# A change to a kernel

A Trainium2 kernel in Tile for eight cores. Each change is traced through the code before it is run; then its result is given, and at the end why.

## The inputs

From the reference program:

~~~python
D_MODEL = 1024
BATCH = 1
SEQ = 256
DEPTH = 2
HEAD_DIM = 64
A_HEADS = 8
B_HEADS = 4
C_HEADS = 4
A_WIDTH = A_HEADS * HEAD_DIM
B_WIDTH = B_HEADS * HEAD_DIM
C_WIDTH = C_HEADS * HEAD_DIM
MIX_WIDTH = A_WIDTH + B_WIDTH + C_WIDTH
MOBA_BLOCK = 256
MOBA_TOPK = 3
MOBA_QCHUNK = 128
RET_CHUNK = 256
MLSTM_CHUNK = 128
PAD_MULT = 256
CONV_K = 4
RMS_EPS = 1e-6
HEAD_NORM_EPS = 1e-5
ROPE_BASE = 10000.0
SPLIT_SIZES = [A_WIDTH] * 4 + [B_WIDTH] * 4 + [C_WIDTH] * 5 + [C_HEADS, C_HEADS]
N_IN = sum(SPLIT_SIZES)
kernel_name = "hymba_style_moba_retention_mlstm_trunk"
_drawn_inputs = setup_float32
def setup_float32(seed: int = 0) -> dict:
    key = jax.random.key(0)
    ks = jax.random.split(key, 12)
    f32 = jnp.float32
    x = jax.random.normal(ks[0], (BATCH, SEQ, D_MODEL), f32)
    norm_w = 1.0 + 0.02 * jax.random.normal(ks[1], (DEPTH, D_MODEL), f32)
    w_in = jax.random.normal(ks[2], (DEPTH, D_MODEL, N_IN), f32) * D_MODEL ** -0.5
    conv_w = jax.random.normal(ks[3], (DEPTH, CONV_K, 2 * C_WIDTH), f32) * CONV_K ** -0.5
    conv_b = 0.02 * jax.random.normal(ks[4], (DEPTH, 2 * C_WIDTH), f32)
    i_bias = 0.1 * jax.random.normal(ks[5], (DEPTH, C_HEADS), f32)
    f_bias = jnp.linspace(3.0, 6.0, C_HEADS, dtype=f32)[None, :] + 0.1 * jax.random.normal(ks[6], (DEPTH, C_HEADS), f32)
    gate_bias = jnp.concatenate([i_bias, f_bias], axis=-1)
    ret_norm_w = 1.0 + 0.02 * jax.random.normal(ks[7], (DEPTH, B_WIDTH), f32)
    mlstm_norm_w = 1.0 + 0.02 * jax.random.normal(ks[8], (DEPTH, C_WIDTH), f32)
    w_out = jax.random.normal(ks[9], (DEPTH, MIX_WIDTH, D_MODEL), f32) * MIX_WIDTH ** -0.5
    final_norm_w = 1.0 + 0.02 * jax.random.normal(ks[10], (D_MODEL,), f32)
    return {"x": x, "norm_w": norm_w, "w_in": w_in, "conv_w": conv_w, "conv_b": conv_b,
            "gate_bias": gate_bias, "ret_norm_w": ret_norm_w, "mlstm_norm_w": mlstm_norm_w,
            "w_out": w_out, "final_norm_w": final_norm_w}
def setup_float32(seed=0):
    import zlib
    import numpy as np
    out = dict(_drawn_inputs(seed))
    spreads = {}
    factors = {'conv_b': 5.166, 'ret_norm_w': 5.813, 'mlstm_norm_w': 7.318, 'final_norm_w': 2.912}
    for name, (base, spread) in spreads.items():
        noise = np.random.default_rng([zlib.crc32(name.encode()), seed]).standard_normal(out[name].shape)
        drawn = base * np.exp(spread * noise) if base else spread * noise
        out[name] = __import__('jax').numpy.asarray(drawn.astype(out[name].dtype))
    for name, factor in factors.items():
        out[name] = (out[name] * factor).astype(out[name].dtype)
    return out
def setup_inputs():
    return {k: jnp.asarray(v).astype(jnp.bfloat16) for k, v in setup_float32(0).items()}
~~~

## The kernel

This version passes the check below.

~~~python
import math
import numpy as np
import concourse.bass as bass
from concourse import mybir
BF = mybir.dt.bfloat16
F32 = mybir.dt.float32
ALU = mybir.AluOpType
ACTF = mybir.ActivationFunctionType
AX = mybir.AxisListType
GROUPS = [list(range(8))]
NEG = -1.0e30
def input_shard_spec():
    eight = ("core_a", "core_b", "hbm")
    return {"w_out": (None, None, eight), "final_norm_w": (eight,)}
def _tables():
    cb = np.zeros((8, 128, 512), np.float32)
    fl = np.zeros((8, 128, 12), np.float32)
    theta = 1.0 / (10000.0 ** np.linspace(0.0, 1.0, 32))
    ang = np.arange(256)[None, :] * theta[:, None]
    cos, sin = np.cos(ang), np.sin(ang)
    cos64 = np.concatenate([cos, cos], 0)
    sin64 = np.concatenate([sin, -sin], 0)
    for r in range(8):
        slope = 2.0 ** (-(r + 1))
        fl[r, 64, 8:12] = (-slope, 0.0, 0.0, 1.0)
        fl[r, 65, 8:12] = (0.0, 1.0, slope, 0.0)
        if r < 4:
            cb[r, :, 0:256] = np.concatenate([cos64, cos64], 0)
            cb[r, :, 256:512] = np.concatenate([sin64, sin64], 0)
            fl[r, :, 1] = 1.0
            fl[r, :, 3] = 20.0
            fl[r, :, 7] = math.log(2.0 ** (5.0 + r) - 1.0)
        else:
            fl[r, :, 0] = 1.0
            fl[r, :, 2] = 0.5
            fl[r, :, 5] = 2.0
    return cb, fl
def kernel(tc, ins, outs):
    import ml_dtypes
    nc = tc.nc
    x, w_in, w_out = ins["x"], ins["w_in"], ins["w_out"]
    out = outs[0]
    V, S, G, T = nc.vector, nc.scalar, nc.gpsimd, nc.tensor
    cb_np, fl_np = _tables()
    cb_d = nc.inline_tensor(cb_np.astype(ml_dtypes.bfloat16), name="cb_tab")
    fl_d = nc.inline_tensor(fl_np, name="fl_tab")
    ENG = mybir.EngineType
    with (
        tc.sbuf_pool(name="const", bufs=1) as cp,
        tc.sbuf_pool(name="work", bufs=2) as wp,
        tc.psum_pool(name="psum", bufs=1) as pp,
        tc.manual_schedule(engines={ENG.PE, ENG.DVE, ENG.Activation, ENG.SP}),
    ):
        def bank(i, dt=F32):
            return pp.tile([128, 512 if dt == F32 else 1024], dt, name=f"bank{i}", tag=f"bank{i}")
        xs = [cp.tile([128, 1024], BF, name=f"xs{b}") for b in range(2)]
        nrow = cp.tile([16, 128], BF, name="nrow")
        crow = cp.tile([16, 128], BF, name="crow")
        fl = cp.tile([128, 12], F32, name="fl")
        gb8 = cp.tile([128, 2, 8], BF, name="gb8")
        fw = cp.tile([128, 128], BF, name="fw")
        cb = cp.tile([128, 512], BF, name="cb")
        xown = cp.tile([128, 2, 128], BF, name="xown")
        Wt = [cp.tile([128, 8, 584], BF, name=f"w{l}") for l in range(2)]
        Wo = [cp.tile([128, 8, 128], BF, name=f"wo{l}") for l in range(2)]
        wv = [w_in[l].rearrange("(k p) n -> p k n", p=128) for l in range(2)]
        wgr = [cp.tile([128, 8, 8], BF, name=f"wgr{l}") for l in range(2)]
        crowf = cp.tile([16, 512], BF, name="crowf")
        onesf = cp.tile([128, 128], F32, name="onesf")
        V.memset(onesf[:], 1.0)
        zrow = cp.tile([128, 256], F32, name="zrow")
        V.memset(zrow[:], 0.0)
        onesb = cp.tile([128, 256], BF, name="onesb")
        V.memset(onesb[:], 1.0)
        hrow = cp.tile([4, 256], BF, name="hrow")
        V.memset(crow[:], 0.0)
        identf = cp.tile([128, 128], F32, name="identf")
        G.affine_select(out=identf[:], in_=onesf[:], pattern=[[1, 128]], compare_op=ALU.is_equal, fill=0.0, base=0, channel_multiplier=-1)
        tri = cp.tile([128, 128], BF, name="tri")
        G.affine_select(out=tri[:], in_=onesb[:, 0:128], pattern=[[1, 128]], compare_op=ALU.is_ge, fill=0.0, base=0, channel_multiplier=-1)
        ntri = cp.tile([128, 128], BF, name="ntri")
        G.tensor_scalar(out=ntri[:], in0=tri[:], scalar1=-1.0, scalar2=1.0, op0=ALU.mult, op1=ALU.mult)
        nones = cp.tile([128, 128], BF, name="nones")
        V.memset(nones[:], -1.0)
        cmask = cp.tile([128, 128], BF, name="cmask")
        G.affine_select(out=cmask[:], in_=zrow[:, 0:128], pattern=[[-1, 128]], compare_op=ALU.is_ge, fill=NEG, base=0, channel_multiplier=1)
        iot = cp.tile([128, 256], F32, name="iot")
        G.iota(iot[64:66, :], pattern=[[1, 256]], base=0, channel_multiplier=0, allow_small_or_imprecise_dtypes=True)
        qkx = [cp.tile([66, 256], BF, name=f"qkx{h}") for h in range(2)]
        maskE = cp.tile([128, 128], F32, name="maskE")
        G.affine_select(out=maskE[:], in_=zrow[:, 0:128], pattern=[[1, 128]], compare_op=ALU.is_ge, fill=1.0e30, base=0, channel_multiplier=-1)
        def piece(l, c0, off, n=64):
            nc.sync.dma_start(out=Wt[l][:, :, c0:c0 + n], in_=wv[l][:, :, off if isinstance(off, slice) else bass.ds(off, n)])
        def load_wo(l):
            for h in range(2):
                nc.sync.dma_start(out=Wo[l][64 * h:64 * h + 64], in_=w_out[l, 512 * h:512 * h + 512, :].rearrange("(r p) n -> p r n", p=64))
        nc.sync.dma_start(out=nrow[:], in_=ins["norm_w"].rearrange("l (k p) -> (l k) p", p=128))
        spid = nc.sync.partition_id()
        S.dma_start(out=xs[0][:], in_=x[0, 0:128, :])
        S.dma_start(out=xs[1][:], in_=x[0, 128:256, :])
        S.preload_act_table_set("natural_log_exp_and_others")
        st = spid // 4
        ubase = nc.sync.snap(spid * 64 + st * 768 + 2048)
        piece(0, 128, ubase)
        nc.sync.dma_start(out=fl[:], in_=fl_d[bass.ds(spid, 1)].rearrange("o p n -> p (o n)"))
        nc.sync.dma_start(out=gb8[:], in_=ins["gate_bias"][:, :].unsqueeze(0).to_broadcast([128, 2, 8]))
        with nc.allow_non_contiguous_dma(reason="gate columns"):
            nc.sync.dma_start(out=wgr[0][:], in_=wv[0][:, :, 4352:4360])
        piece(0, 192, ubase + 256)
        G.dma_start(out=crowf[0:8, :], in_=ins["conv_w"].rearrange("l j c -> (l j) c"))
        G.dma_start(out=crowf[8:10, :], in_=ins["conv_b"][:, :])
        ugate = nc.sync.snap(spid * 64 + st * 1024 + 2816)
        abase = nc.sync.snap(spid * 64)
        vpid = nc.vector.partition_id()
        vc = nc.vector.snap(vpid % 4)
        vc64 = nc.vector.snap((vpid % 4) * 64)
        vn1 = nc.vector.snap(vpid + 8)
        G.dma_start(out=hrow[0:2, :], in_=ins["ret_norm_w"][:, :])
        G.dma_start(out=hrow[2:4, :], in_=ins["mlstm_norm_w"][:, :])
        nc.sync.dma_start(out=cb[:], in_=cb_d[bass.ds(spid, 1)].rearrange("o p n -> p (o n)"))
        piece(0, 0, abase)
        piece(0, 64, abase + 512)
        piece(0, 448, ubase + 512)
        piece(0, 512, ubase + 768)
        piece(0, 384, abase + 1024)
        piece(0, 320, ugate)
        piece(0, 256, abase + 1536)
        load_wo(0)
        nc.sync.dma_start(out=xown[:], in_=x[0].rearrange("(b p) d -> p b d", p=128)[:, :, bass.ds(spid * 128, 128)])
        def warm(n, cols=256):
            wps = bank(7)
            for _ in range(n):
                T.matmul(wps[:, 0:cols], lhsT=onesb[:, 0:128], rhs=onesb[:, 0:cols], start=True, stop=True)
        eps6 = cp.tile([128, 1], F32, name="eps6")
        V.memset(eps6[:], 1e-6)
        eps5 = cp.tile([128, 1], F32, name="eps5")
        V.memset(eps5[:], 1e-5)
        yU = cp.tile([128, 2, 128], F32, name="yU")
        V.memset(yU[:], 0.0)
        pexp = cp.tile([128, 2], F32, name="pexp")
        V.memset(pexp[:], -0.5)
        pbs = [cp.tile([128, 260], BF, name=f"pb{l}") for l in range(2)]
        for l in range(2):
            V.memset(pbs[l][:, 0:4], 0.0)
        vt = [cp.tile([128, 2, 130], BF, name=f"v{l}") for l in range(2)]
        identb = cp.tile([128, 128], BF, name="identb")
        V.tensor_copy(identb[:], identf[:])
        ident = identb[:]
        permb = cp.tile([128, 128], BF, name="permb")
        pv = permb[:].rearrange("p (g h c) -> p g h c", g=2, h=2)
        iv = identf[:].rearrange("p (g h c) -> p g h c", g=2, h=2)
        V.tensor_copy(pv[:, :, 0, :], iv[:, :, 1, :])
        V.tensor_copy(pv[:, :, 1, :], iv[:, :, 0, :])
        perm = permb[:]
        warm(8)
        ncp = bank(6, BF)
        T.transpose(ncp[:, 0:16], nrow[:, :], ident[0:16, 0:16])
        ncol = cp.tile([128, 16], F32, name="ncol")
        V.tensor_copy(ncol[:], ncp[:, 0:16])
        hT0 = cp.tile([128, 8, 256], BF, name="hT0")
        ss0 = cp.tile([128, 2], F32, name="ss0")
        tps = [[(bank(2, BF), 0), (bank(3, BF), 4)], [(bank(4, BF), 0), (bank(5, BF), 4), (bank(1, BF), 6)]]
        for b in range(2):
            junk = wp.tile([128, 1024], BF, name="junk")
            S.activation(junk[:], xs[b][:], ACTF.Square, accum_out=ss0[:, b:b + 1])
        def tp(b, k, n=1):
            p, k0 = [g for g in tps[b] if g[1] <= k][-1]
            return p[:, (k - k0) * 128:(k - k0 + n) * 128]
        def tposes(b):
            for k in range(8):
                T.transpose(tp(b, k), xs[b][:, k * 128:(k + 1) * 128], ident)
        def evac(b, k0, k1):
            V.tensor_tensor(out=hT0[:, k0:k1, b * 128:(b + 1) * 128], in0=tp(b, k0, k1 - k0).rearrange("p (k t) -> p k t", t=128),
                            in1=ncol[:, k0:k1].unsqueeze(2).to_broadcast([128, k1 - k0, 128]), op=ALU.mult)
        def evac_act(b, k):
            S.activation(hT0[:, k, b * 128:(b + 1) * 128], tp(b, k), ACTF.Copy, scale=ncol[:, k:k + 1])
        def wgate(l):
            V.tensor_scalar(out=Wt[l][:, :, 576:578], in0=wgr[l][:].rearrange("p k (a c) -> p k a c", a=2)[:, :, :, bass.ds(vc, 1)].rearrange("p k a c -> p k (a c)"), scalar1=fl[:, 0:1], scalar2=None, op0=ALU.mult)
        def rs_from(dst, src, eps, scale):
            S.activation(dst, src, ACTF.Ln, bias=eps[:], scale=scale)
            S.activation(dst, dst, ACTF.Exp, scale=-0.5)
        gb = cp.tile([128, 2, 2], F32, name="gb")
        dg = cp.tile([128, 2, 5, 128], BF, name="dg")
        ccol = cp.tile([128, 10], F32, name="ccol")
        cols = cp.tile([128, 16], F32, name="cols")
        nw1 = cp.tile([128, 1], F32, name="nw1")
        hwu = cp.tile([128, 2], F32, name="hwu")
        hcol = cp.tile([128, 4], F32, name="hcol")
        hsel = cp.tile([4, 128], BF, name="hsel")
        V.memset(hsel[:, 0:64], 0.0)
        tposes(0)
        evac(0, 0, 4)
        tposes(1)
        evac(0, 4, 8)
        warm(6)
        rc0 = cp.tile([128, 2], F32, name="rc0")
        evac_act(1, 6)
        S.activation(rc0[:], ss0[:], ACTF.Ln, bias=eps6[:], scale=1.0 / 1024.0)
        evac_act(1, 7)
        S.activation(rc0[:], rc0[:], ACTF.Exp, scale=-0.5)
        evac(1, 0, 4)
        wgate(0)
        evac(1, 4, 6)
        RB0 = cp.tile([128, 256], F32, name="RB0")
        tab = cp.tile([128, 2, 256], BF, name="tab")
        ccols = [ccol, cp.tile([128, 10], F32, name="ccol1")]
        def diags(l):
            if l:
                V.tensor_copy(ccols[1][:], ccol[:])
            ccol_ = ccols[l]
            for j in (4, 0, 1, 2):
                c = ccol_[:, 8 + l:9 + l] if j == 4 else ccol_[:, 4 * l + j:4 * l + j + 1]
                G.tensor_scalar(out=dg[:, l, j, :], in0=ident, scalar1=c, scalar2=1.0, op0=ALU.mult, op1=ALU.mult)
        def mktab(l):
            V.tensor_scalar(out=tab[:, l, :], in0=cb[:, 0:256], scalar1=ccol[:, 4 * l + 3:4 * l + 4], scalar2=None, op0=ALU.add)
        def consts_b():
            h2 = wp.tile([128, 2], F32, name="h2")
            G.tensor_scalar(out=hwu[:], in0=hcol[:, 0:2], scalar1=fl[:, 1:2], scalar2=0.5, op0=ALU.mult, op1=ALU.mult)
            G.tensor_scalar(out=h2[:], in0=hcol[:, 2:4], scalar1=fl[:, 0:1], scalar2=0.5, op0=ALU.mult, op1=ALU.mult)
            G.tensor_tensor(out=hwu[:], in0=hwu[:], in1=h2[:], op=ALU.add)
        def make_layer(l, hT, RB, rc):
            w = Wt[l]
            t = {}
            B2 = [128, 2, 64]
            def sb(name, shape, dt=F32):
                t[name] = wp.tile(shape, dt, name=name)
                return t[name]
            def proj(dst, c0, ks=range(8)):
                for k in ks:
                    T.matmul(dst, lhsT=w[:, k, c0:c0 + 128], rhs=hT[:, k, :], start=(k == 0), stop=(k == 7))
            def gates(b):
                t[f"gp{b}"] = bank(3 if b else 0)
                for k in range(8):
                    T.matmul(t[f"gp{b}"][:, 0:2], lhsT=hT[:, k, b * 128:(b + 1) * 128], rhs=w[:, k, 576:578], start=(k == 0), stop=(k == 7))
            def if2(b):
                if b == 0:
                    sb("if2", [128, 2, 2])
                V.scalar_tensor_tensor(out=t["if2"][:, b, :], in0=t[f"gp{b}"][:, 0:2], scalar=rc[:, b:b + 1], in1=gb[:, l, :], op0=ALU.mult, op1=ALU.add)
            def af():
                i = t["if2"]
                af = sb("af", [128, 2])
                V.scalar_tensor_tensor(out=af[:], in0=i[:, :, 1], scalar=-1.0, in1=i[:, :, 1], op0=ALU.mult, op1=ALU.max)
                S.activation(af[:], af[:], ACTF.Exp, scale=-1.0)
                S.activation(af[:], af[:], ACTF.Ln, bias=1.0)
            def set0():
                S.preload_act_table_set("exp_and_others")
            def set6():
                S.preload_act_table_set("natural_log_exp_and_others")
            def ihl():
                h = sb("ih", [128, 2, 2], BF)
                V.tensor_copy(h[:, 0, :], t["if2"][:, :, 0])
                V.tensor_tensor(out=h[:, 1, :], in0=t["if2"][:, :, 0], in1=h[:, 0, :], op=ALU.subtract)
            def lf():
                h, f = sb("lh", [128, 2, 2], BF), sb("lf", [128, 2])
                V.scalar_tensor_tensor(out=h[:, 0, :], in0=t["if2"][:, :, 1], scalar=0.0, in1=t["af"][:], op0=ALU.min, op1=ALU.subtract)
                V.scalar_tensor_tensor(out=f[:], in0=t["if2"][:, :, 1], scalar=0.0, in1=t["af"][:], op0=ALU.min, op1=ALU.subtract)
                V.tensor_tensor(out=h[:, 1, :], in0=f[:], in1=h[:, 0, :], op=ALU.subtract)
            def abi():
                t["ab"] = p = bank(4)
                for b in range(2):
                    for j in range(2):
                        T.matmul(p[:, b * 128:(b + 1) * 128], lhsT=t["ih"][:, j, b:b + 1].to_broadcast([128, 128]), rhs=ident, start=(j == 0 and b == 0), stop=False)
            def abf():
                p, h = t["ab"], t["lh"]
                for j in range(2):
                    last = j == 1
                    T.matmul(p[:, 0:128], lhsT=h[:, j, 0:1].to_broadcast([128, 128]), rhs=ntri[:], start=False, stop=False)
                    T.matmul(p[:, 128:256], lhsT=h[:, j, 0:1].to_broadcast([128, 128]), rhs=nones[:], start=False, stop=False)
                    T.matmul(p[:, 128:256], lhsT=h[:, j, 1:2].to_broadcast([128, 128]), rhs=ntri[:], start=False, stop=last)
            def fp():
                t["fp"] = p = bank(0)
                h = t["lh"]
                for j in range(2):
                    T.matmul(p[:, 0:2], lhsT=tri[:], rhs=h[:, j, :], start=(j == 0), stop=False)
                for j in range(2):
                    T.matmul(p[:, 1:2], lhsT=onesb[:, 0:128], rhs=h[:, j, 0:1], start=False, stop=(j == 1))
            def ac():
                V.tensor_tensor(out=sb("ac", [128, 2])[:], in0=t["if2"][:, :, 0], in1=t["fp"][:, 0:2], op=ALU.subtract)
            def fc():
                V.tensor_scalar(out=sb("fc", [128, 2])[:], in0=t["fp"][:, 0:2], scalar1=-1.0, scalar2=math.log(2.0), op0=ALU.mult, op1=ALU.add)
            def scan():
                V.tensor_tensor_scan(out=sb("mx", [128, 384])[:, 0:256], data0=t["ab"][:, 0:256], data1=zrow[:], initial=0.0, op0=ALU.max, op1=ALU.max)
            def mrow():
                h = sb("mh", [1, 2, 256], BF)
                S.copy(h[:, 0, :], t["mx"][0:1, 0:256])
                G.tensor_tensor(out=h[:, 1, :], in0=t["mx"][0:1, 0:256], in1=h[:, 0, :], op=ALU.subtract)
            def mp():
                t["mp"] = p = bank(7)
                for b in range(2):
                    for j in range(2):
                        T.matmul(p[:, b:b + 1], lhsT=t["mh"][:, j, b * 128:(b + 1) * 128], rhs=onesb[0:1, 0:1], start=(b == 0 and j == 0), stop=(b == 1 and j == 1))
            def masks():
                mx = t["mx"]
                V.tensor_tensor(out=mx[:, 256:384], in0=mx[:, 128:256], in1=maskE[:], op=ALU.add)
                G.tensor_tensor(out=mx[:, 0:128], in0=mx[:, 0:128], in1=maskE[:], op=ALU.add)
            def exps():
                et = sb("et", [128, 384])
                S.activation(et[:, 256:384], t["mx"][:, 256:384], ACTF.Exp, bias=t["ac"][:, 1:2], scale=-1.0)
                S.activation(et[:, 0:256], t["mx"][:, 0:256], ACTF.Exp, bias=t["ac"][:, 0:1], scale=-1.0)
            def flo():
                f = sb("flo", [128, 2])
                for b in range(2):
                    S.activation(f[:, b:b + 1], t["mp"][:, b:b + 1], ACTF.Exp, scale=-1.0, bias=t["fc"][:, b:b + 1])
            def pu(ks):
                if 0 in ks:
                    t["pu"] = bank(1)
                proj(t["pu"][:, 0:256], 128, ks)
            def pb():
                V.tensor_tensor(out=pbs[l][:, 4:260], in0=t["pu"][:, 0:256], in1=RB[:], op=ALU.mult)
            def upre():
                t["up"] = p = bank(3)
                T.matmul(p[:, 0:256], lhsT=dg[:, l, 4, :], rhs=onesb[:, 0:256], start=True, stop=False)
            def conv():
                p = t["up"]
                for j in range(3):
                    T.matmul(p[:, 0:256], lhsT=dg[:, l, j, :], rhs=pbs[l][:, 1 + j:257 + j], start=False, stop=False)
                T.matmul(p[:, 0:256], lhsT=ident, rhs=t["pc"][:], start=False, stop=False)
                T.matmul(p[:, 0:256], lhsT=perm, rhs=t["psn"][:], start=False, stop=True)
            def eu():
                S.activation(sb("eu", [128, 256])[:], t["up"][:, 0:256], ACTF.Tanh, bias=fl[:, 3:4], scale=fl[:, 2:3])
            def quku():
                V.scalar_tensor_tensor(out=sb("qu", [64, 256], BF)[:], in0=t["eu"][0:64], scalar=1.0, in1=t["up"][0:64, 0:256], op0=ALU.add, op1=ALU.mult)
                V.scalar_tensor_tensor(out=sb("ku", [64, 256], BF)[:], in0=t["eu"][64:128], scalar=1.0, in1=t["up"][64:128, 0:256], op0=ALU.add, op1=ALU.mult)
            def su():
                t["su"] = p = bank(0)
                T.matmul(p[:, 0:256], lhsT=t["ku"][:, 0:128], rhs=t["qu"][:], start=True, stop=True)
                T.matmul(p[:, 256:384], lhsT=t["ku"][:, 128:256], rhs=t["qu"][:, 128:256], start=True, stop=True)
            def pa(ks):
                if 0 in ks:
                    t["pa"] = bank(5)
                proj(t["pa"][:, 0:256], 0, ks)
            def qa():
                t["qa"] = qkx[0]
                V.scalar_tensor_tensor(out=t["qa"][0:64, :], in0=t["pa"][0:64, 0:256], scalar=0.125, in1=RB[0:64, :], op0=ALU.mult, op1=ALU.mult)
            def ka():
                t["ka"] = qkx[1]
                V.tensor_tensor(out=t["ka"][0:64, :], in0=t["pa"][64:128, 0:256], in1=RB[64:128, :], op=ALU.mult)
            def sam():
                t["sa"] = p = bank(1)
                T.matmul(p[:, 0:128], lhsT=ident, rhs=cmask[:], start=True, stop=False)
                T.matmul(p[:, 256:384], lhsT=ident, rhs=cmask[:], start=False, stop=False)
            def sa():
                p, q, k = t["sa"], t["qa"], t["ka"]
                T.matmul(p[:, 0:128], lhsT=q[:, 0:128], rhs=k[:, 0:128], start=False, stop=False)
                for i in range(2):
                    T.matmul(p[:, 128 + 128 * i:256 + 128 * i], lhsT=q[:, 128:256], rhs=k[:, 128 * i:128 * i + 128], start=False, stop=(i == 1))
            def nm():
                n = sb("nm", [128, 2])
                V.tensor_reduce(out=n[:, 0:1], in_=t["sa"][:, 0:128], axis=AX.X, op=ALU.max, negate=True)
                V.tensor_reduce(out=n[:, 1:2], in_=t["sa"][:, 128:384], axis=AX.X, op=ALU.max, negate=True)
            def pm():
                p, s = sb("pm", [128, 384], BF), sb("sm", [128, 2])
                S.activation(p[:, 0:128], t["sa"][:, 0:128], ACTF.Exp, bias=t["nm"][:, 0:1], accum_out=s[:, 0:1])
                S.activation(p[:, 128:384], t["sa"][:, 128:384], ACTF.Exp, bias=t["nm"][:, 1:2], accum_out=s[:, 1:2])
            def ptp():
                t["ptp"] = p = bank(5, BF)
                for i in range(3):
                    T.transpose(p[:, i * 128:(i + 1) * 128], t["pm"][:, i * 128:(i + 1) * 128], ident)
            def pt():
                S.copy(sb("pt", [128, 384], BF)[:], t["ptp"][:, 0:384])
            def tok(b, ks=range(8)):
                if 0 in ks:
                    t[f"tk{b}"] = bank(6 if b else 2)
                for k in ks:
                    T.matmul(t[f"tk{b}"][:, 0:192], lhsT=hT[:, k, b * 128:(b + 1) * 128], rhs=w[:, k, 384:576], start=(k == 0), stop=(k == 7))
            def tok1a():
                tok(1, range(4))
            def tok1b():
                tok(1, range(4, 8))
            def pc():
                V.tensor_tensor(out=sb("pc", [128, 256], BF)[:], in0=pbs[l][:, 4:260], in1=tab[:, l, :], op=ALU.mult)
            def psn():
                (G if l else V).tensor_tensor(out=sb("psn", [128, 256], BF)[:], in0=pbs[l][:, 4:260], in1=cb[:, 256:512], op=ALU.mult)
            def vv(b):
                S.activation(vt[l][:, b, 0:128], t[f"tk{b}"][:, 0:128], ACTF.Copy, scale=rc[:, b:b + 1])
            def vvv(b):
                V.tensor_scalar(out=vt[l][:, b, 0:128], in0=t[f"tk{b}"][:, 0:128], scalar1=rc[:, b:b + 1], scalar2=None, op0=ALU.mult)
            def arc():
                G.tensor_scalar(out=sb("arc", [128, 2])[:], in0=rc[:], scalar1=fl[:, 2:3], scalar2=1.0, op0=ALU.mult, op1=ALU.mult)
                G.tensor_scalar(out=sb("hrc", [128, 2])[:], in0=rc[:], scalar1=0.5, scalar2=1.0, op0=ALU.mult, op1=ALU.mult)
            def eo(b):
                if b == 0:
                    sb("eo", [128, 2, 64])
                S.activation(t["eo"][:, b, :], t[f"tk{b}"][:, 128:192], ACTF.Tanh, bias=fl[:, 3:4], scale=t["arc"][:, b:b + 1])
            def wm():
                V.scalar_tensor_tensor(out=sb("wm", [128, 384], BF)[:], in0=t["su"][:, 0:384], scalar=0.03125, in1=t["et"][:], op0=ALU.mult, op1=ALU.mult)
            def ou():
                t["ou"] = p = bank(4)
                m, v = t["wm"], vt[l]
                T.matmul(p[:, 0:65], lhsT=m[:, 0:128], rhs=v[:, 0, 64:129], start=True, stop=True)
                T.matmul(p[:, 66:131], lhsT=m[:, 128:256], rhs=v[:, 0, 64:129], start=True, stop=False)
                T.matmul(p[:, 66:131], lhsT=m[:, 256:384], rhs=v[:, 1, 64:129], start=False, stop=True)
            def hh1():
                ouv = t["ou"][:, 0:132].rearrange("p (b c) -> p b c", b=2)
                dd, d1 = sb("dd", [128, 2]), sb("d1", [128, 2])
                V.tensor_tensor(out=d1[:], in0=ouv[:, :, 64], in1=t["flo"][:], op=ALU.max)
                h = sb("hh", B2)
                V.scalar_tensor_tensor(out=h[:], in0=t["eo"][:], scalar=1.0, in1=ouv[:, :, 0:64], op0=ALU.add, op1=ALU.mult)
                V.scalar_tensor_tensor(out=dd[:], in0=ouv[:, :, 64], scalar=-1.0, in1=d1[:], op0=ALU.mult, op1=ALU.max)
                G.tensor_tensor(out=dd[:], in0=dd[:], in1=dd[:], op=ALU.mult)
            def hh2():
                h = t["hh"]
                bs, mv, q4 = sb("bs", [128, 2, 6]), sb("mv", [128, 2, 2]), sb("q4", [128, 2])
                for b in range(2):
                    V.bn_stats(out=bs[:, b, :], in_=h[:, b, :])
                for b in range(2):
                    V.bn_aggr(out=mv[:, b, :], in_=bs[:, b, :])
                V.scalar_tensor_tensor(out=q4[:], in0=t["dd"][:], scalar=1e-5, in1=mv[:, :, 1], op0=ALU.mult, op1=ALU.add)
                rq = sb("rq", [128, 2])
                G.tensor_tensor(out=rq[:], in0=q4[:], in1=pexp[:], op=ALU.pow)
                G.tensor_tensor(out=rq[:], in0=rq[:], in1=rc[:], op=ALU.mult)
            def rqa():
                V.reciprocal(t["sm"][:], t["sm"][:])
                V.tensor_tensor(out=sb("rqa", [128, 2])[:], in0=rc[:], in1=t["sm"][:], op=ALU.mult)
            def oa():
                t["oa"] = p = bank(0)
                q, v = t["pt"], vt[l]
                T.matmul(p[:, 0:64], lhsT=q[:, 0:128], rhs=v[:, 0, 0:64], start=True, stop=True)
                T.matmul(p[:, 64:128], lhsT=q[:, 128:256], rhs=v[:, 0, 0:64], start=True, stop=False)
                T.matmul(p[:, 64:128], lhsT=q[:, 256:384], rhs=v[:, 1, 0:64], start=False, stop=True)
            def gg(b):
                t[f"gg{b}"] = p = bank(3 if b else 2)
                for k in range(8):
                    T.matmul(p[:, 0:128], lhsT=hT[:, k, b * 128:(b + 1) * 128], rhs=w[:, k, 256:384], start=(k == 0), stop=(k == 7))
            def eg(b):
                if b == 0:
                    sb("eg", [128, 2, 128])
                S.activation(t["eg"][:, b, :], t[f"gg{b}"][:, 0:128], ACTF.Tanh, scale=t["hrc"][:, b:b + 1])
            def sg(b):
                if b == 0:
                    sb("sg", [128, 2, 128])
                V.scalar_tensor_tensor(out=t["sg"][:, b, :], in0=t["eg"][:, b, :], scalar=1.0, in1=t[f"gg{b}"][:, 0:128], op0=ALU.add, op1=ALU.mult)
            def ya():
                y = sb("yA", B2, BF)
                for b in range(2):
                    V.scalar_tensor_tensor(out=y[:, b, :], in0=t["oa"][:, 64 * b:64 * b + 64], scalar=t["rqa"][:, b:b + 1], in1=t["sg"][:, b, 0:64], op0=ALU.mult, op1=ALU.mult)
            def yt():
                u = sb("yt", B2)
                for b in range(2):
                    V.scalar_tensor_tensor(out=u[:, b, :], in0=t["hh"][:, b, :], scalar=t["mv"][:, b, 0:1], in1=t["sg"][:, b, 64:128], op0=ALU.subtract, op1=ALU.mult)
            def yu():
                V.tensor_tensor(out=yU[:, :, 64:128], in0=t["yt"][:], in1=t["rq"][:].unsqueeze(2).to_broadcast(B2), op=ALU.mult)
            def yma():
                yp = bank(1, BF)
                for b in range(2):
                    T.transpose(yp[0:64, b * 128:(b + 1) * 128], t["yA"][:, b, :], ident)
                S.activation(yma_[l][:], yp[0:64, 0:256], ACTF.Copy, scale=0.5)
            def ymu():
                yp = [bank(5), bank(6)]
                for b in range(2):
                    T.transpose(yp[b][:, 0:128], yU[:, b, :], identf[:])
                S.activation(ymu_[l][0][64:128, :], yp[0][64:128, 0:128], ACTF.Copy, scale=hwu[64:128, l:l + 1])
                V.tensor_scalar(out=ymu_[l][1][64:128, :], in0=yp[1][64:128, 0:128], scalar1=hwu[64:128, l:l + 1], scalar2=None, op0=ALU.mult)
            env = dict(locals())
            env["warm"] = warm
            return lambda names: [env[n.split(":")[0]](*([eval(n.split(":")[1])] if ":" in n else [])) for n in names.split()] and t
        yma_ = [cp.tile([64, 256], BF, name=f"yma{l}") for l in range(2)]
        ymu_ = [[cp.tile([128, 128], BF, name=f"ymu{l}{b}") for b in range(2)] for l in range(2)]
        yas = [cp.tile([128, 8, 256], BF, name=f"yas{l}") for l in range(2)]
        def split_gather(l):
            def run():
                y = yas[l]
                dst = [y[0:64], y[64:128, :, 0:128], y[64:128, :, 128:256]]
                src = [yma_[l][:], ymu_[l][0][64:128, :], ymu_[l][1][64:128, :]]
                with tc.collective(replica_groups=GROUPS, shared_outs=dst, sems=3) as cc:
                    incs = [cc.remote_dma_broadcast_einops(dst[i], src[i], remote_sem=cc.sems[i], repeat="R p f -> S p R f") for i in range(3)]
                    for i in range(3):
                        cc.wait_inc(cc.sems[i], incs[i], acquire=[dst[i]])
                return y
            return run
        def gather(dst, src):
            with tc.collective(replica_groups=GROUPS, shared_outs=[dst], sems=1) as cc:
                (recv,) = cc.sems
                inc = cc.remote_dma_broadcast_einops(dst, src, remote_sem=recv, repeat="R p f -> S p R f")
                cc.wait_inc(recv, inc, acquire=[dst])
        def w2_piece(i, held=False):
            if i == 0:
                with nc.allow_non_contiguous_dma(reason="gate columns"):
                    nc.sync.dma_start(out=wgr[1][:], in_=wv[1][:, :, 4352:4360])
                return
            v1 = [(128, ubase), (192, ubase + 256), (448, ubase + 512), (512, ubase + 768), (384, abase + 1024), (0, abase), (64, abase + 512), (320, ugate), (256, abase + 1536)][i - 1]
            if held is not False:
                V.tensor_copy(Wt[1][64:128, 0, v1[0]:v1[0] + 2], held)
            piece(1, *v1)
        for i in range(6):
            w2_piece(i)
        def rc_split(rc, l):
            h = cp.tile([128, 2, 2], BF, name=f"rch{l}")
            def hi():
                V.tensor_copy(h[:, 0, :], rc[:])
            def lo():
                V.tensor_tensor(out=h[:, 1, :], in0=rc[:], in1=h[:, 0, :], op=ALU.subtract)
            return h, hi, lo
        def rb_mm(h):
            rb = bank(6)
            for b in range(2):
                for j in range(2):
                    T.matmul(rb[:, b * 128:(b + 1) * 128], lhsT=h[:, j, b:b + 1].to_broadcast([128, 128]), rhs=ident, start=(j == 0), stop=(j == 1))
            return rb
        rch0, rhi0, rlo0 = rc_split(rc0, 0)
        L = make_layer(0, hT0, RB0, rc0)
        def mkgb(l):
            V.scalar_tensor_tensor(out=gb[:, l, :], in0=gb8[:, l, :].rearrange("p (a c) -> p a c", a=2)[:, :, bass.ds(vc, 1)].rearrange("p a c -> p (a c)"), scalar=fl[:, 0:1], in1=fl[:, 6:8], op0=ALU.mult, op1=ALU.add)
        L("gates:0 gates:1")
        mkgb(0)
        rhi0()
        L("if2:0")
        rlo0()
        L("pu:range(8) if2:1 af")
        rb = rb_mm(rch0)
        V.tensor_copy(crow[0:10, 0:64], crowf[0:10, bass.ds(vc64, 64)])
        V.tensor_copy(crow[0:10, 64:128], crowf[0:10, 256:512][:, bass.ds(vc64, 64)])
        S.copy(RB0[:], rb[:, 0:256])
        L("ihl")
        ccp = bank(2, BF)
        T.transpose(ccp[:, 0:16], crow[:, :], ident[0:16, 0:16])
        L("abi warm:3 lf set0")
        V.tensor_scalar(out=ccol[:], in0=ccp[:, 0:10], scalar1=fl[:, 0:1], scalar2=None, op0=ALU.mult)
        diags(0)
        for h in range(2):
            G.tensor_scalar(out=qkx[h][64:66, :], in0=iot[64:66, :], scalar1=fl[64:66, 8 + 2 * h:9 + 2 * h], scalar2=fl[64:66, 9 + 2 * h:10 + 2 * h], op0=ALU.mult, op1=ALU.add)
        for l in range(2):
            for b in range(2):
                G.tensor_copy(vt[l][:, b, 128:129], fl[:, 5:6])
        L("pb arc abf fp")
        mktab(0)
        L("pc psn scan pa:range(4) upre conv pa:range(4,8) warm:3 ac fc masks")
        L("eu exps mrow quku qa ka su sam sa tok:0 tok:1 wm nm vv:0 eo:0 vvv:1")
        mkgb(1)
        diags(1)
        V.tensor_copy(hsel[:, 64:128], hrow[:, bass.ds(vc64, 64)])
        hcp = bank(7, BF)
        T.transpose(hcp[:, 16:20], hsel[:, :], ident[0:4, 0:4])
        V.tensor_copy(hcol[:], hcp[:, 16:20])
        consts_b()
        L("pm mp flo eo:1")
        V.tensor_copy(nw1[:], ncol[:, bass.ds(vn1, 1)])
        L("gg:0 ou ptp gg:1 hh1 hh2 pt eg:0 eg:1 rqa sg:0 oa sg:1 ya yt warm:6")
        ga = split_gather(0)
        L("yma warm:3 yu ymu set6 warm:9")
        for i in (6, 7):
            w2_piece(i, ymu_[0][1][64:128, 0:2])
        mktab(1)
        wgate(1)
        ya0 = ga()
        x1p = [bank(0), bank(2)]
        for b in range(2):
            T.matmul(x1p[b][:, 0:128], lhsT=xown[:, b, :], rhs=ident, start=True, stop=False)
        for b in range(2):
            for r in range(8):
                T.matmul(x1p[b][:, 0:128], lhsT=Wo[0][:, r, :], rhs=ya0[:, r, b * 128:(b + 1) * 128], start=False, stop=(r == 7))
        x1n = [cp.tile([128, 128], BF, name=f"x1n{b}") for b in range(2)]
        x1m = cp.tile([128, 256], BF, name="x1m")
        sq = cp.tile([128, 256], BF, name="sq")
        for b in range(2):
            if b:
                V.tensor_scalar(out=x1n[b][:], in0=x1p[b][:, 0:128], scalar1=nw1[:], scalar2=None, op0=ALU.mult)
            else:
                S.activation(x1n[b][:], x1p[b][:, 0:128], ACTF.Copy, scale=nw1[:])
            S.activation(sq[:, b * 128:(b + 1) * 128], x1p[b][:, 0:128], ACTF.Square)
        warm(4)
        sp_ = bank(6)
        for b in range(2):
            T.matmul(sp_[:, b:b + 1], lhsT=sq[:, b * 128:(b + 1) * 128], rhs=onesb[:, 0:1], start=True, stop=True)
        warm(3)
        ssm = cp.tile([128, 2], F32, name="ssm")
        V.tensor_copy(ssm[:], sp_[:, 0:2])
        for b in range(2):
            V.tensor_copy(x1m[:, b * 128:(b + 1) * 128], x1p[b][:, 0:128])
        hT1 = cp.tile([128, 8, 256], BF, name="hT1")
        ssa = cp.tile([128, 8, 2], F32, name="ssa")
        with tc.collective(replica_groups=GROUPS, shared_outs=[hT1[:], ssa[:]], sems=3) as cc:
            incs = []
            for b in range(2):
                incs.append(cc.remote_dma_broadcast_einops(hT1[:, :, b * 128:(b + 1) * 128], x1n[b][:], remote_sem=cc.sems[b], repeat="R p f -> S p R f"))
            inc2 = cc.remote_dma_broadcast_einops(ssa[:], ssm[:], remote_sem=cc.sems[2], repeat="R p f -> S p R f")
            cc.wait_inc(cc.sems[0], incs[0], acquire=[hT1[:, :, 0:128]])
            cc.wait_inc(cc.sems[1], incs[1], acquire=[hT1[:, :, 128:256]])
            cc.wait_inc(cc.sems[2], inc2, acquire=[ssa[:]])
        ss1 = cp.tile([128, 2], F32, name="ss1")
        L = None
        V.tensor_reduce(out=ss1[:], in_=ssa[:].rearrange("p r b -> p b r"), axis=AX.X, op=ALU.add)
        rc1 = cp.tile([128, 2], F32, name="rc1")
        rs_from(rc1[:], ss1[:], eps6, 1.0 / 1024.0)
        RB1 = cp.tile([128, 256], F32, name="RB1")
        rch1, rhi1, rlo1 = rc_split(rc1, 1)
        L = make_layer(1, hT1, RB1, rc1)
        L("gates:0 tok:0 gates:1 pu:range(5)")
        L("if2:0")
        rhi1()
        L("if2:1")
        rlo1()
        L("af")
        rb = rb_mm(rch1)
        L("pu:range(5,8) ihl")
        for i in (8, 9):
            w2_piece(i, hT1[64:128, 0, 128:130])
        V.tensor_copy(Wo[1][0:64, 0, 0:2], hT1[0:64, 0, 128:130])
        load_wo(1)
        nc.sync.dma_start(out=fw[:], in_=ins["final_norm_w"][:].unsqueeze(0).to_broadcast([128, 128]))
        S.copy(RB1[:], rb[:, 0:256])
        L("set0 lf pb abi abf fp arc vv:0 eo:0 pa:range(8) psn scan pc ac fc masks mrow qa ka upre conv eu exps tok:1 sam sa mp quku flo su gg:0 vv:1 eo:1 nm wm warm:2 ou gg:1 pm eg:0 ptp eg:1 hh1 hh2 warm:5 pt rqa oa sg:0 sg:1 ya yt warm:6")
        ga = split_gather(1)
        L("yma warm:4 yu ymu set6 warm:5")
        ya1 = ga()
        op = [bank(0), bank(2)]
        om = [cp.tile([128, 128], BF, name=f"om{b}") for b in range(2)]
        oss = [cp.tile([128, 1], F32, name=f"oss{b}") for b in range(2)]
        oma = [cp.tile([128, 8, 128], BF, name=f"oma{b}") for b in range(2)]
        osa = [cp.tile([128, 8, 1], F32, name=f"osa{b}") for b in range(2)]
        for b in range(2):
            T.matmul(op[b][:, 0:128], lhsT=x1m[:, b * 128:(b + 1) * 128], rhs=ident, start=True, stop=False)
        for b in range(2):
            for r in range(8):
                T.matmul(op[b][:, 0:128], lhsT=ya1[:, r, b * 128:(b + 1) * 128], rhs=Wo[1][:, r, :], start=False, stop=(r == 7))
        junk3 = wp.tile([128, 128], F32, name="junk3")
        for b in range(2):
            S.activation(junk3[:], op[b][:, 0:128], ACTF.Square, accum_out=oss[b][:])
            V.tensor_tensor(out=om[b][:], in0=op[b][:, 0:128], in1=fw[:], op=ALU.mult)
        with tc.collective(replica_groups=GROUPS, shared_outs=[oma[0][:], oma[1][:], osa[0][:], osa[1][:]], sems=4) as cc:
            dsts = (osa[0], oma[0], osa[1], oma[1])
            incs = [cc.remote_dma_broadcast_einops(d[:], m[:], remote_sem=cc.sems[i], repeat="R p f -> S p R f") for i, (d, m) in enumerate(zip(dsts, (oss[0], om[0], oss[1], om[1])))]
            for i, d in enumerate(dsts):
                cc.wait_inc(cc.sems[i], incs[i], acquire=[d[:]])
        st_ = cp.tile([128, 2], F32, name="st")
        fin = cp.tile([128, 2, 1024], BF, name="fin")
        def rstd(b):
            V.tensor_reduce(out=st_[:, b:b + 1], in_=osa[b][:].rearrange("p r o -> p o r"), axis=AX.X, op=ALU.add)
            rs_from(st_[:, b:b + 1], st_[:, b:b + 1], eps6, 1.0 / 1024.0)
        def emit(b, c0, c1, e):
            V.tensor_scalar(out=fin[:, b, 128 * c0:128 * c1], in0=oma[b][:, c0:c1].rearrange("p r d -> p (r d)"), scalar1=st_[:, b:b + 1], scalar2=None, op0=ALU.mult)
            e.dma_start(out=out[0, b * 128:(b + 1) * 128, 128 * c0:128 * c1], in_=fin[:, b, 128 * c0:128 * c1])
        rstd(0)
        rstd(1)
        emit(0, 0, 2, nc.sync)
        emit(0, 2, 8, S)
        emit(1, 0, 4, nc.sync)
        emit(1, 4, 8, S)
~~~

## The check

Each version is built for the chip and then run in the instruction-level simulator with its race detector on. The run must end, and the outputs must be finite and agree with the reference within bounds. A version can fail by a data race, a semaphore race, a deadlock, NaN or inf, wrong values, a read of memory that it has not written, or a refusal by the build. The simulator fills memory that was never written with NaN and refuses most reads of bytes that still belong to an earlier tile. Tile gives a tile its slot at its first write; tiles of one tag take their slots in the order in which the code first writes them, while other ready work may be reordered; a deadlock over slots is found when the kernel is built.

## Change 1, to the kernel above

~~~diff
--- before.py
+++ after.py
@@ -208,9 +208,12 @@
             if l:
                 V.tensor_copy(ccols[1][:], ccol[:])
             ccol_ = ccols[l]
-            for j in (4, 0, 1, 2):
+            for j in (4, 0) if l == 0 else (4, 0, 1, 2):
                 c = ccol_[:, 8 + l:9 + l] if j == 4 else ccol_[:, 4 * l + j:4 * l + j + 1]
                 G.tensor_scalar(out=dg[:, l, j, :], in0=ident, scalar1=c, scalar2=1.0, op0=ALU.mult, op1=ALU.mult)
+        def dgv():
+            for j in (1, 2, 3):
+                V.tensor_scalar(out=dg[:, 0, j, :], in0=ident, scalar1=ccol[:, j:j + 1], scalar2=None, op0=ALU.mult)
         def mktab(l):
             V.tensor_scalar(out=tab[:, l, :], in0=cb[:, 0:256], scalar1=ccol[:, 4 * l + 3:4 * l + 4], scalar2=None, op0=ALU.add)
         def consts_b():
@@ -254,7 +257,8 @@
                 h, f = sb("lh", [128, 2, 2], BF), sb("lf", [128, 2])
                 V.scalar_tensor_tensor(out=h[:, 0, :], in0=t["if2"][:, :, 1], scalar=0.0, in1=t["af"][:], op0=ALU.min, op1=ALU.subtract)
                 V.scalar_tensor_tensor(out=f[:], in0=t["if2"][:, :, 1], scalar=0.0, in1=t["af"][:], op0=ALU.min, op1=ALU.subtract)
-                V.tensor_tensor(out=h[:, 1, :], in0=f[:], in1=h[:, 0, :], op=ALU.subtract)
+            def lf2():
+                V.tensor_tensor(out=t["lh"][:, 1, :], in0=t["lf"][:], in1=t["lh"][:, 0, :], op=ALU.subtract)
             def abi():
                 t["ab"] = p = bank(4)
                 for b in range(2):
@@ -310,10 +314,12 @@
             def upre():
                 t["up"] = p = bank(3)
                 T.matmul(p[:, 0:256], lhsT=dg[:, l, 4, :], rhs=onesb[:, 0:256], start=True, stop=False)
+            def conv3():
+                p = t["up"]
+                for j in range(3 if l else 4):
+                    T.matmul(p[:, 0:256], lhsT=dg[:, l, j, :], rhs=pbs[l][:, 1 + j:257 + j], start=False, stop=False)
             def conv():
                 p = t["up"]
-                for j in range(3):
-                    T.matmul(p[:, 0:256], lhsT=dg[:, l, j, :], rhs=pbs[l][:, 1 + j:257 + j], start=False, stop=False)
                 T.matmul(p[:, 0:256], lhsT=ident, rhs=t["pc"][:], start=False, stop=False)
                 T.matmul(p[:, 0:256], lhsT=perm, rhs=t["psn"][:], start=False, stop=True)
             def eu():
@@ -368,7 +374,7 @@
             def tok1b():
                 tok(1, range(4, 8))
             def pc():
-                V.tensor_tensor(out=sb("pc", [128, 256], BF)[:], in0=pbs[l][:, 4:260], in1=tab[:, l, :], op=ALU.mult)
+                V.tensor_tensor(out=sb("pc", [128, 256], BF)[:], in0=pbs[l][:, 4:260], in1=tab[:, l, :] if l else cb[:, 0:256], op=ALU.mult)
             def psn():
                 (G if l else V).tensor_tensor(out=sb("psn", [128, 256], BF)[:], in0=pbs[l][:, 4:260], in1=cb[:, 256:512], op=ALU.mult)
             def vv(b):
@@ -522,20 +528,20 @@
         for l in range(2):
             for b in range(2):
                 G.tensor_copy(vt[l][:, b, 128:129], fl[:, 5:6])
-        L("pb arc abf fp")
-        mktab(0)
-        L("pc psn scan pa:range(4) upre conv pa:range(4,8) warm:3 ac fc masks")
-        L("eu exps mrow quku qa ka su sam sa tok:0 tok:1 wm nm vv:0 eo:0 vvv:1")
+        L("lf2 pb arc abf fp")
+        dgv()
+        L("pc psn scan upre conv3 pa:range(4) conv pa:range(4,8) ac fc masks")
         mkgb(1)
+        V.tensor_copy(hsel[:, 64:128], hrow[:, bass.ds(vc64, 64)])
+        warm(3)
+        hcp = bank(4, BF)
+        T.transpose(hcp[:, 16:20], hsel[:, :], ident[0:4, 0:4])
+        L("eu exps mrow quku qa ka tok:0 su tok:1 sam sa wm nm vv:0 eo:0 vv:1 eo:1")
+        V.tensor_copy(hcol[:], hcp[:, 16:20])
+        V.tensor_copy(nw1[:], ncol[:, bass.ds(vn1, 1)])
         diags(1)
-        V.tensor_copy(hsel[:, 64:128], hrow[:, bass.ds(vc64, 64)])
-        hcp = bank(7, BF)
-        T.transpose(hcp[:, 16:20], hsel[:, :], ident[0:4, 0:4])
-        V.tensor_copy(hcol[:], hcp[:, 16:20])
         consts_b()
-        L("pm mp flo eo:1")
-        V.tensor_copy(nw1[:], ncol[:, bass.ds(vn1, 1)])
-        L("gg:0 ou ptp gg:1 hh1 hh2 pt eg:0 eg:1 rqa sg:0 oa sg:1 ya yt warm:6")
+        L("pm gg:0 mp flo ou ptp gg:1 hh1 hh2 pt eg:0 eg:1 rqa sg:0 oa sg:1 ya yt warm:4")
         ga = split_gather(0)
         L("yma warm:3 yu ymu set6 warm:9")
         for i in (6, 7):
@@ -599,7 +605,7 @@
         load_wo(1)
         nc.sync.dma_start(out=fw[:], in_=ins["final_norm_w"][:].unsqueeze(0).to_broadcast([128, 128]))
         S.copy(RB1[:], rb[:, 0:256])
-        L("set0 lf pb abi abf fp arc vv:0 eo:0 pa:range(8) psn scan pc ac fc masks mrow qa ka upre conv eu exps tok:1 sam sa mp quku flo su gg:0 vv:1 eo:1 nm wm warm:2 ou gg:1 pm eg:0 ptp eg:1 hh1 hh2 warm:5 pt rqa oa sg:0 sg:1 ya yt warm:6")
+        L("set0 lf lf2 pb abi abf fp arc vv:0 eo:0 pa:range(8) psn scan pc ac fc masks mrow qa ka upre conv3 conv eu exps tok:1 sam sa mp quku flo su gg:0 vv:1 eo:1 nm wm warm:2 ou gg:1 pm eg:0 ptp eg:1 hh1 hh2 warm:5 pt rqa oa sg:0 sg:1 ya yt warm:6")
         ga = split_gather(1)
         L("yma warm:4 yu ymu set6 warm:5")
         ya1 = ga()
~~~

### Trace

1. Hunks in diff order.
 - `diags`: for l=0 Pool builds only `dg` slots 4 and 0. New `dgv` builds `dg[:, 0, 1..3]` on the vector engine.
 - `lf` loses its last line, which becomes `lf2` (tiles `lh`, `lf`).
 - `conv` is split. `conv3` runs 4 taps for layer 0 and 3 for layer 1, in bank 3.
 - `pc` for layer 0 multiplies by `cb[:, 0:256]` instead of `tab[:, 0, :]`.
 - Layer 0 call order: `mktab(0)` goes, `dgv()` enters, the `hsel`/`hcp` transpose moves earlier and from bank 7 to bank 4, `tok:0` passes `su`, `vvv:1` becomes `vv:1`, `eo:1` and `gg:0` move up, `nw1` moves up, one warm count changes.
 - Layer 1 list gains `lf2` and `conv3`.

2. Does the convolution keep its value? Before, layer 0 added taps 0 to 2 plus `ident` times `pc`, where pc = pb·(cos + w3), with w3 from `mktab(0)`: `ccol[:, 4*l+3]`, column 3.
 Now pc = pb·cos, and `conv3` runs j = 0, 1, 2, 3. At j=0 it reads `pbs[0][:, 1:257]`, at j=2 `3:259`, at j=3 `4:260`. The tile is 260 wide, so the last trip stays in bounds, and `4:260` is exactly the slice that `pc` reads. Tap 3 therefore contributes w3·pb and the sum is the same.
 The old code rounded cos + w3 to bf16; the new one rounds w3 and cos apart, which is no coarser in kind. On cores r<4 `ccol` is scaled by `fl[:, 0:1]` = 0, so the diagonals are zero; on r≥4 `cb` is zero. Both cases agree with the old formula.

3. Who writes `dg[:, 0, 0..4]` before `upre` and `conv3`? The tile is `[128, 2, 5, 128]`, so index 3 exists. `diags(0)` traces slots 4 and 0 on Pool. `dgv()` traces `for j in (1, 2, 3)` with `scalar1=ccol[:, j:j + 1]`; column j equals 4·0+j, the right tap. `ccol` is written in full by `V.tensor_scalar(out=ccol[:], ...)` earlier in the trace.
 `dgv()` stands between the `"lf2 pb arc abf fp"` list and the one with `upre conv3`, so all five slots are written before their reads. The dependency between the engines is drawn from the tile accesses. For l=1, slots 4, 0, 1, 2 are built and `range(3 if l else 4)` reads 0 to 2; slot 3 of layer 1 stays unwritten and unread.
 Operands: bf16 SBUF input and output with an fp32 `[128, 1]` scalar. The Trainium skill's VectorE page lets a per-partition scalar be read at its own dtype.

4. Is `tab[:, 0, :]` still read? The only reader is `pc`, whose `in1` is now `tab[:, l, :] if l else cb[:, 0:256]`. Layer 1 still has `mktab(1)`. `cb` was loaded by the sync queue and `psn` already reads its other half. Nothing reads the unwritten half of `tab`.

5. `lf2`: does `abf` or `fp` read `t["lh"][:, 1, :]` before it exists? `lf` does `h, f = sb("lh", ...), sb("lf", ...)`, so `t["lh"]` and `t["lf"]` are set. In layer 0 `lf` is in `"abi warm:3 lf set0"` and `lf2` heads the list holding `abf fp`. In layer 1 the order is `lf lf2 pb abi abf fp`. The names `lf2` and `conv3` enter `env` through `dict(locals())`.
 Can this make a loop between PE and DVE? DVE runs lf, `ccol`, lf2; `ccol` needs the `ccp` transpose, which PE issues before `abi` and `abf`. PE's `abf` then waits for lf2. No wait points backward.

6. The interleaving `upre conv3 pa:range(4) conv pa:range(4,8)`: `up` is bank 3, `pa` is bank 5. The PSUM page clears `has_written` per bank by the first matmul of a group, so `pa` at k=0 leaves bank 3 alone. The `up` group starts in `upre` and stops at the `perm` matmul in `conv`. PE's `conv3` waits for `pb` and `dgv`, both ahead of `pc psn scan` on DVE; `scan` needs `abf`, already issued on PE. No cycle.

7. `hcp = bank(4, BF)` against the other bank 4 tiles. The previous tile is `ab`: writers `abi`, `abf`; sole reader `scan`, in the preceding list. `masks` and `mrow` read `mx` in SBUF. So the transpose waits for `scan`, which depends on nothing later. The next tile is `ou`, in the list after `V.tensor_copy(hcol[:], hcp[:, 16:20])`. That copy stands on DVE after `nm`, which needs `sa`, and PE issues `sa` before `ou`. The slot frees.
 The transpose writes four bf16 columns from 16: even count, word-aligned, so the PSUM page's two-slot rule does no harm. `hsel[:, 0:64]` comes from the memset, `64:128` from the copy just before; `hrow` from Pool's DMAs.

8. Remaining banks in layer 0.
 - Bank 2: `ccp` read by `ccol`; `tk0` read by `vv:0` and `eo:0`; `gg:0` follows both.
 - Bank 0: `fp` read by `ac` and `fc`, then `su`, read by `wm`, then `oa`.
 - Bank 6: `rb` read by the `RB0` copy, then `tk1`, read by `vv:1` and `eo:1`, then `ymu`.
 - Bank 3: `up` read by `eu` and `quku`, then `gg:1`.
 - Bank 7: `warm(3)`, then `mp`, read by `flo`, before `warm:4`.
 - Bank 1: `pu`, then `sa`, read by `nm` and `pm`, before `yma`.
 In each, the last reader is traced before the next first write.

9. Engine streams after the reorder. ACT: `eu exps mrow vv:0 eo:0 vv:1 eo:1 pm flo`. `vv:1` needs `tok:1`, on PE ahead of `sam sa`. `pm` needs `nm` from DVE, which needs `wm`, fed by `exps` and `su`. PE: `tok:0 su tok:1 sam sa gg:0 mp ou ptp`; `gg:0` waits on `eo:0`, `ptp` on `pm`, `mp` on `mh` from ACT and Pool. All point backward in the trace.
 `vv:1` writes the same bytes as `vvv:1` did, with the same scale `rc[:, 1:2]`. `eo:1` comes after `eo:0`, which makes the tile, and `arc` is traced in the earlier list.

10. `consts_b` reads `hcol` after its copy; `hwu` is used only in `ymu`. `diags(1)` copies `ccol` into `ccols[1]` before Pool reads it. `nw1` reads `ncol`, long written, and is used after the gather.

11. Weighing: no step left a fault open. The riskiest new access is the first read of `dg[:, 0, 3, :]` by `conv3`, closed by `for j in (1, 2, 3)` in `dgv`, traced before it; second is `hcp` in bank 4, closed by the `hcol` copy ahead of `ou`. The forecast is that the version will build, run to its end and agree with the reference.

Verdict before the run: it passes the check (chance of passing: 93 in 100).

### Result

The version passed the check.

## Why change 1 passed

A near version deadlocked:

~~~text
concourse.bass_interp.DeadlockException: Deadlock detected!
Tile bank7_406 (needed by I-407, InstMatmult from kernel.py::133) is waiting for a slot of tag 'bank7' (without tag= or offset=, a tile's tag is its name) of pool 'psum' (bufs=1); all of that tag's slots are held by bank7_404.
If the tiles on a line above must be live at the same time, raise bufs= for their tag or give some of them another tag.
Core 0, ins I-408, InstMatmult from kernel.py::133 deadlocked waiting for instruction I-407, InstMatmult from kernel.py::133 to start in instruction I-408
[cut]
~~~

From that version to this one:

~~~diff
--- before.py
+++ after.py
@@ -534,7 +534,8 @@
         mkgb(1)
         V.tensor_copy(hsel[:, 64:128], hrow[:, bass.ds(vc64, 64)])
-        hcp = bank(7, BF)
+        warm(3)
+        hcp = bank(4, BF)
         T.transpose(hcp[:, 16:20], hsel[:, :], ident[0:4, 0:4])
-        L("warm:3 eu exps mrow quku qa ka tok:0 su tok:1 sam sa wm nm vv:0 eo:0 vv:1 eo:1")
+        L("eu exps mrow quku qa ka tok:0 su tok:1 sam sa wm nm vv:0 eo:0 vv:1 eo:1")
         V.tensor_copy(hcol[:], hcp[:, 16:20])
         V.tensor_copy(nw1[:], ncol[:, bass.ds(vn1, 1)])
~~~

The easiest place to break is the early `hcp` transpose. It now precedes a long PE list, while its only reader, `V.tensor_copy(hcol[:], hcp[:, 16:20])`, is issued on DVE after `nm`.

The near version put `hcp` in bank 7 and then ran `warm:3`, which asks for a new bank 7 tile. With `bufs=1`, the first warm matmul must wait until the `hcol` copy has released `hcp`. That copy sits behind `nm` on DVE; `nm` reads `sa`, and `sa` sits behind `warm:3` on PE. The wait closes on itself.

The message fits: `bank7_406`, needed by the matmult I-407, waits for the slot held by `bank7_404`, and I-408 waits for I-407. That `bank7_404` is `hcp` is likely, since the message does not name the variable.

Here `warm(3)` runs first, and no reader holds its tile. `hcp = bank(4, BF)` follows `ab`, whose only reader is `scan`. The next bank 4 tile is `ou`, and everything the `hcol` copy waits for on PE, `sa` included, is issued before `ou`. The deciding rule, that a tag's one slot must be freed before its next tile can take it, comes from the message and the code's `bufs=1`. In the kernel before the change, the copy came straight after the bank 7 transpose.

On a chip. No chip run of this version is shown, and a pass in the simulator leaves that open.

The trace in hindsight. The forecast was right. Step 7 decided it: it followed bank 4 from `scan` through the `hcol` copy to `ou` and saw that `sa` precedes `ou` on PE. Step 8 closed bank 7 with `warm(3)` before `mp`. No step that the forecast rests on is false. Step 9's remark that `nm` needs `wm` holds only as queue order on DVE, since `nm` reads `sa` alone. Step 8 lists banks 2, 0, 6, 3, 7 and 1 and leaves out bank 5, where `ptp` follows `pa` after `qa` and `ka` have read it. Step 11 ranked `dg[:, 0, 3, :]` above `hcp`, though the near version shows the bank of `hcp` to be the tighter place. The pass settles, for the simulator, the two split convolution lists and the early `gg:0`.

To carry over. When a PSUM write moves ahead of a list of work but its reader stays behind it, look for any tile of the same one-slot tag first written in between on an engine that the reader indirectly waits for. Idle `warm` matmuls take a bank too.
